# A change to a kernel

A Trainium2 kernel in raw Bass. Each change is traced through the code before it is run; then its result is given, and at the end why.

## The inputs

From the reference program:

~~~python
D_MODEL = 1024
BATCH = 1
SEQ = 256
DEPTH = 2
D_MIX = D_MODEL
SB_HEAD_DIM = 64
SB_HEADS = (D_MIX // 2) // SB_HEAD_DIM
SB_WIDTH = SB_HEADS * SB_HEAD_DIM
SB_BLOCK = 128
GLA_HEADS = 4
GLA_DV = (D_MIX // 2) // GLA_HEADS
GLA_DK = GLA_DV // 2
GLA_K_WIDTH = GLA_HEADS * GLA_DK
GLA_V_WIDTH = GLA_HEADS * GLA_DV
GLA_RANK = 16
GLA_GATE_NORM = 16.0
GLA_CHUNK = 64
D_IN_PROJ = 3 * SB_WIDTH + 2 * GLA_K_WIDTH + 2 * GLA_V_WIDTH + GLA_RANK
N_GROUPS = 4
EXPERTS_PER_GROUP = 8
TOP_K_IN_GROUP = 2
D_EXPERT = 256
N_MOD = 6
EPS = 1e-6
MIX_WIDTH = D_MODEL
LRU_WIDTH = MIX_WIDTH // 2
LRU_BLOCKS = 8
LRU_BLOCK_DIM = LRU_WIDTH // LRU_BLOCKS
CONV_WIDTH = 4
LRU_C = 8.0
N_HEADS = 8
HEAD_DIM = (MIX_WIDTH - LRU_WIDTH) // N_HEADS
N_KV = 2
Q_PER_KV = N_HEADS // N_KV
NSA_WIDTH = N_HEADS * HEAD_DIM
KV_WIDTH = N_KV * HEAD_DIM
N_BRANCHES = 3
CMP_BLOCK = 32
CMP_STRIDE = 16
SEL_BLOCK = 64
SEL_TOPN = 16
WINDOW = 512
Q_BLOCK = 128
FORCE_BONUS = 1e4
NEG = -1e30
PEER_HEADS = 8
def setup_inputs(seed=0):
    out = dict(first_inputs(seed))
    for name, value in second_inputs(seed + 1).items():
        if name != "x":
            out[name + "_2"] = value
    return out
def setup_inputs(seed=0):
    import zlib
    import numpy as np
    out = dict(_drawn_inputs(seed))
    spreads = {}
    factors = {'norm_mix': 2.733,
     'b_gk': 2.932,
     'q_gain': 8.0,
     'k_gain': 4.769,
     'gla_gain': 4.872,
     'b_router_grp': 11.707,
     'b_router_exp': 3.533,
     'lru_ba_2': 28.909,
     'lru_bx_2': 8.0,
     'cmp_pos_k_2': 30.392,
     'cmpk_b1_2': 48.414,
     'cmpk_b2_2': 64.0,
     'cmp_pos_v_2': 4.316,
     'cmpv_b1_2': 6.258,
     'cmpv_b2_2': 4.376,
     'gn_lru_g_2': 14.565,
     'gn_nsa_g_2': 15.355}
    for name, (base, spread) in spreads.items():
        noise = np.random.default_rng([zlib.crc32(name.encode()), seed]).standard_normal(out[name].shape)
        drawn = base * np.exp(spread * noise) if base else spread * noise
        out[name] = __import__('jax').numpy.asarray(drawn.astype(out[name].dtype))
    for name, factor in factors.items():
        out[name] = (out[name] * factor).astype(out[name].dtype)
    return out
~~~

## The kernel

This version passes the check below. Parts that the changes do not touch are left out, as marked.

~~~python
import itertools
import math
from contextlib import ExitStack
import numpy as np
import concourse.bass as bass
from concourse import mybir
F32 = mybir.dt.float32
U32 = mybir.dt.uint32
F32R = mybir.dt.float32r
ACT = mybir.ActivationFunctionType
ALU = mybir.AluOpType
AX = mybir.AxisListType
P = 128
D = 1024
KT = D // P
# ... lines 16 to 18 left out
NMOD = 6
# ... lines 20 to 37 left out
RING = 4
RING_AT = 32768
ARENA = RING_AT + 13824
TMW = 2 * NKV * HD + NH * 3
W1_IN, W1_OUT = 24, 8
LN_BANK = (6, 0)
W1_ORDER = [*range(16), *range(20, 24), *range(16, 20), *range(24, 32)]
ADA_FIRST, ADA_REST = 2 * KT, (NMOD - 2) * KT
ADA_RING, ADA_AT, ADA_HEAD = 6, 29440, 10
MOE_PAIRS = 3 * (NE - EPG)
MOE_RAW = 6
BIG_TILES = 2
TILES = BIG_TILES + NG - 1
SLOTS_N = TILES * P
W2_IN, W2_OUT, W2_Q = 20, 8, 16
P_ORDER = [0, 1, 4, 5, 8, 9, 6, 7, 2, 3]
W2_ORDER = [*(2 * j + q for j in P_ORDER for q in range(2)), *range(W2_IN, W2_IN + W2_OUT)]
OUT_BANK = (4, 5, 0, 1)
EARLY, EARLY_1, LATE = 36, 16, 4
GDEEP = 6
PEER_SLOTS = 2 * PK - EARLY
PEER_STEP = 4
def moe_units():
    units, turn = [], 0
    for j in range(EPG):
        for tile in range(BIG_TILES):
            units.append((turn, 0, j, tile))
        turn += 1
        if j < EPG // 2:
            for s in range(4 * j, 4 * j + 4):
                units.append((turn, 1 + s // EPG, s % EPG, BIG_TILES + s // EPG))
                turn += 1
        else:
            units.append((turn, NG - 1, 2 * (j - EPG // 2), TILES - 1))
            turn += 1
    return units
MU = moe_units()
NU = len(MU)
MU_LAST = {turn: u for u, (turn, _, _, _) in enumerate(MU)}
# ... lines 77 to 82 stand in the diff
        order += [(turn + 2, p) for turn, last in MU_LAST.items() for p in range(2) if u == last and turn + 2 in MU_OF]
        order += [(turn + 2, 2) for turn, last in MU_LAST.items() if u == last + 3 and turn + 2 in MU_OF]
    return order
RT_PE = {"logits": 1, "tokens": 2, "ranks": 3, "tokens_1": 4, "gather": 5, "shares": 11, "selT": 12, "out": 13}
RT_N = 16
GA_N = 6
RT_DVE = {"group": 1, "order": 2, "select": 4, "top": 5, "shares": 6, "cw": 7}
def load_order(order):
    order = list(order)
    for turn in SHARED:
        rest = [pair for pair in order if pair not in ((turn, 0), (turn, 1))]
        at = max(rest.index((turn - 2, 2)) + 1, order.index((turn, 1)) - 1)
        order = rest[:at] + [(turn, 0), (turn, 1)] + rest[at:]
    return order
LOAD_ORDER = load_order(split_order())
MOE_ORDER = [pair for pair in split_order() if pair[0] not in SHARED]
assert MOE_ORDER == [pair for pair in LOAD_ORDER if pair[0] not in SHARED]
MOE_AT = {pair: n for n, pair in enumerate(MOE_ORDER)}
assert len(MOE_ORDER) == MOE_PAIRS
def _layout(items):
    at, out = 0, {}
    for name, n in items:
        out[name] = (at, n)
        at += n
    return out, at
CST, CST_N = _layout([
    ("ident", P), ("ones", P), ("headblk", P), ("sufneg", P), ("negones", P), ("glamask", P), ("iota", P), ("anyc", TT),
])
TAB, TAB_N = _layout([("sbmask", 384), ("alibi0", NH * P), ("alibi1", NH * T), ("alibic", TT * NH * NCP)])
C1, C1_N = _layout([
    ("norm_mix", 8), ("norm_ffn", 8), ("b_ada", 48), ("b_gk", 2), ("q_gain", 1), ("k_gain", 1), ("gla_gain", 1),
])
C2, C2_N = _layout([
    ("b_in", W2_IN), ("conv_w", 16), ("conv_b", LT), ("lru_ba", LT), ("lru_bx", LT), ("lam", LT), ("gn_lru", LT),
    ("gn_nsa", LT), ("ln1_g", 8), ("ln1_b", 8), ("ln2_g", 8), ("ln2_b", 8), ("b1k", 1), ("b1v", 1), ("b2k", 1),
    ("pos_k", CB // 2), ("pos_v", CB // 2),
])
CMPW = 16 * HD
X2, X2_N = _layout([("w1k", CMPW), ("w1v", CMPW), ("w2k", 2 * HD), ("w2v", HD), ("wa", LT * P), ("wx", LT * P)])
SEMS = """x_load cst_load col_load row_load slot_done ada_used ada_acc ada_ps csilu pair_evac x_ready x_part norm_sq
# ... lines 123 to 130 left out
def program(nc, a, out, plan=None, dumps=None):
    plan = plan or [("mix", 0), ("moe", 0), ("mix", 1), ("moe", 1), ("nsa", 0), ("peer", 0), ("nsa", 1), ("peer", 1)]
    ctx = ExitStack()
    with ctx:
        def sb(name, shape, dt=F32):
            return ctx.enter_context(nc.sbuf_tensor(name, shape, dt))
        S = {n: ctx.enter_context(nc.semaphore(n)) for n in SEMS}
# ... lines 138 to 161 left out
        mods = sb("mods", [P, DEPTH, NMOD * KT])
# ... lines 163 to 167 left out
        def c1(l, name, j=0, n=None):
            o, m = C1[name]
            return col1[:, l, o + j:o + (m if n is None else j + n)]
        def c2(l, name, j=0, n=None):
            o, m = C2[name]
            return col2[:, l, o + j:o + (m if n is None else j + n)]
# ... lines 174 to 187 left out
        ADA = area([("ring", (3, D)), ("acc", (NMOD, D))], RING_AT + 4 * SLOT)
        ADA_SLOT = [ADA["ring"][:, n] for n in range(3)] + [arena[:, ADA_AT + D * n:ADA_AT + D * n + D] for n in range(3)]
        M = area([
            ("qk", (8, T)), ("qkn", (8, T)), ("gqk", (4, T)), ("gr", (4, T)), ("sbv", (TT, 512)), ("gv", (TT, 512)),
            ("sq", (8, T)), ("rsq", (8, T)), ("z0", (4 * 384,)), ("e0", (4 * 384,)), ("z1", (4 * 384,)), ("e1", (4 * 384,)),
            ("wglr", (KT, RANK)), ("gk2", (2 * P,)), ("glr", (T,)), ("rs", (T,)), ("mixT", (KT, T)),
# ... lines 194 to 261 left out
        def slot_base():
            at, got = 0, {}
            for k, l in plan:
                got[k, l] = at
                at += {"mix": W1_IN + W1_OUT, "moe": 0, "nsa": W2_IN + W2_OUT, "peer": W2_Q + EARLY + PEER_SLOTS}[k]
            return got, at
        BASE, _ = slot_base()
# ... lines 269 to 280 left out
        SIDX = {s: i for i, s in enumerate(plan)}
        TABS = {s: i for i, s in enumerate([s for s in plan if s[0] in ("mix", "nsa")])}
        SPLIT, at = {}, 0
        for k, l in plan:
            SPLIT[k, l] = at
            at += {"peer": PEER_SLOTS}.get(k, 0)
# ... lines 287 to 317 left out
        def _(sp):
# ... lines 319 to 381 left out
            for q, (kind, l) in enumerate(plan):
# ... lines 383 to 385 left out
                if kind == "mix":
                    if l == 0:
                        sp.wait_ge(S["ada_used"], ADA_HEAD)
                    for j in range(W1_IN + W1_OUT):
# ... lines 390 to 408 left out
        def _(pool):
# ... lines 410 to 468 left out
        def _(act):
            A = nc.scalar.activation
            def root(s, rs, bank, eps):
                act.wait_ge(S["norm_ss"], SIDX[s] + 1)
                A(rs, PS[:, bank, 0:T], ACT.Ln, scale=1.0 / D, bias=eps)
# ... lines 474 to 496 left out
            def mix(l):
                s, n0, p0 = ("mix", l), BASE["mix", l], PAIR["mix", l]
# ... lines 499 to 503 left out
                def evac(j):
                    act.wait_ge(S["slot_done"], n0 + 2 * j + 2)
                    A(dst[j], PS[:, (p0 + j) % 4, :].rearrange("p (a b) -> p a b", b=T), ACT.Copy).then_inc(S["pair_evac"], 1)
# ... lines 507 to 566 left out
                for g in range(2):
                    act.wait_ge(S["pv_mm"], 2 * l + g + 1)
                    A(M["mixT"][:, 2 * g:2 * g + 2], PS[:, 5 + g, :].rearrange("p (a b) -> p a b", b=T), ACT.Copy).then_inc(S["outa_ev"], 1)
            def moe(l):
# ... lines 571 to 581 left out
                def gathered(n):
                    act.wait_ge(S["rt_pe"], RT_N * l + RT_PE["gather"] + n)
                    at, src, plain = gathered_part(n)
                    if plain is not None:
# ... lines 586 to 655 left out
            def nsa(l):
                n0, p0, s = BASE["nsa", l], PAIR["nsa", l], SIDX["nsa", l]
# ... lines 658 to 669 left out
                def exps(u):
                    nh, nk, _ = unit_heads(u)
# ... lines 672 to 684 left out
                def rms(q, bank):
                    act.wait_ge(S["g_ss"], 2 * l + q + 1)
                    A(N["rs"][:, T * q:T * q + T], PS[:, bank, 0:T], ACT.Ln, scale=1.0 / 512, bias=LN_EPS)
# ... lines 688 to 748 left out
            def peer(l):
                n0, p0 = BASE["peer", l], PAIR["peer", l]
                for j in range(PH + 1):
                    if j < PH:
                        act.wait_ge(S["slot_done"], n0 + 2 * j + 2)
                        A(Q["pq"][:, 2 * j:2 * j + 2], bank_pair((p0 + j) % 4), ACT.Copy).then_inc(S["pair_evac"], 1)
# ... lines 755 to 802 left out
                n0 += EARLY
                def step(i, first):
                    for j in range(PEER_STEP):
                        for c in range(2):
                            split_hi(("peer", l), EARLY + 2 * j + c, i, 2)
                        act.wait_ge(S["slot_done"], n0 + 1 if first and j == 0 else n0 + 2 * (PEER_STEP * i + j))
                        act.wait_ge(S["pw_ok"], PK * l + EARLY + PEER_STEP * i + j - 1)
                        A(pb[:, j % 2], PS[:, 4 + j, 0:T], ACT.Copy).then_inc(S["up_lo"], 1)
                        act.wait_ge(S["up_sum"], (PK - EARLY) * l + PEER_STEP * i + j + 1)
                        A(pb[:, j % 2], pb[:, j % 2], ACT.Gelu_apprx_tanh).then_inc(S["gelu_ok"], 1)
                step(0, True)
                with act.Fori(1, (PK - EARLY) // PEER_STEP) as i:
                    step(i, False)
                act.wait_ge(S["slot_done"], BASE_SPLIT["peer", l] + PEER_SLOTS)
                for q in range(2):
                    for t in range(TT):
                        last = A(L_["y"][:, t, 512 * q:512 * q + 512], PS[:, 2 * t + q, :], ACT.Copy)
                    last.then_inc(S["y2_ev"], 1)
                layer_norm(l, 1)
            act.wait_ge(S["col_load"], 48)
            A(csil[:], ccol[:], ACT.Silu).then_inc(S["csilu"], 1)
            fns = {"mix": mix, "moe": moe, "nsa": nsa, "peer": peer}
            for kind, l in plan:
                fns[kind](l)
        @block.vector
        def _(dve):
            V = nc.vector
            def ada(l, n0, n1):
                for n in range(l * (ADA_FIRST + ADA_REST) + n0, l * (ADA_FIRST + ADA_REST) + n1):
                    _, k, m = ada_step(n)
                    dve.wait_ge(ada_ready[n % ADA_RING], 16 * (n // ADA_RING + 1))
                    if k == 0:
                        V.tensor_scalar(ADA["acc"][:, m], ADA_SLOT[n % ADA_RING], csil[:, k:k + 1], None, ALU.mult).then_inc(S["ada_used"], 1)
                    else:
                        if m <= 2 or n == l * (ADA_FIRST + ADA_REST) + n0:
                            dve.drain()
                        V.scalar_tensor_tensor(ADA["acc"][:, m], ADA_SLOT[n % ADA_RING], csil[:, k:k + 1], ADA["acc"][:, m],
                                               ALU.mult, ALU.add).then_inc(S["ada_used"], 1)
                    if n - l * (ADA_FIRST + ADA_REST) + 1 in (KT, ADA_FIRST, ADA_FIRST + ADA_REST):
# ... lines 842 to 848 stand in the diff
                    if m0 <= 3 * q + 1 < m1:
                        V.scalar_tensor_tensor(ga[:, q], mod[:, 24 * q + 8:24 * q + 16], 1.0, c1(l, name), ALU.add, ALU.mult)
                dve.drain()
            def norm(s, rs):
                dve.wait_ge(S["norm_rs"], SIDX[s] + 1)
                for k in range(KT):
                    last = V.tensor_tensor(h[:, k], x[:, k], rs, ALU.mult)
                    if SIDX[s]:
                        last.then_inc(S["scaled"], 1)
            def split_lo(s, n, i=0, per=0):
                m = BASE_SPLIT[s] + n
                dve.wait_ge(S["hi_done"], SPLIT[s] + n + 1 + RING * per * i)
                V.tensor_tensor(w_lo[:, m % RING], ring[:, m % RING], w_hi[:, m % RING].bitcast(F32), ALU.subtract)\
                    .then_inc(S["lo_done"], 1)
            def mix(l):
                s, n0, p0 = ("mix", l), BASE["mix", l], PAIR["mix", l]
                if l == 0:
                    dve.wait_ge(S["csilu"], 1)
                    ada(0, 0, KT)
                    norm(s, M["rs"])
                    ada(0, KT, ADA_FIRST)
                    ada_mod(0, 0, 2, 6)
                    dve.drain().then_inc(S["scaled"], KT)
                else:
                    norm(s, M["rs"])
                rest = iter(range(ADA_FIRST, ADA_FIRST + ADA_REST))
                def ada_part(n):
                    got = list(itertools.islice(rest, n))
                    ada(l, got[0], got[-1] + 1)
                ada_part(4)
                dve.wait_ge(S["gl_ln"], l + 1)
                b0, b1 = G["b0"], G["b1"]
                V.scalar_tensor_tensor(b1.rearrange("p (q c) t -> p q (c t)", q=2), G["gy"], 0.0,
                                       b0.rearrange("p (q c) t -> p q (c t)", q=2), ALU.min, ALU.subtract)
                dve.drain()
                V.tensor_scalar(b0, b1, 1.0 / 16.0, None, ALU.mult)
                d, src, dst = 1, b0, b1
                while d < CHUNK:
                    dve.drain()
# ... lines 888 to 890 left out
                assert src is b0
# ... lines 892 to 900 left out
                dve.wait_ge(S["pair_evac"], p0 + 6)
# ... lines 902 to 916 left out
                    dve.wait_ge(S["ln_ok"], 2 * l + g + 1)
                    V.scalar_tensor_tensor(M[f"e{g}"], M[f"z{g}"], 0.0, M[f"e{g}"], ALU.max, ALU.add).then_inc(S["lf_ok"], 1)
                def argument(g):
                    b = 4 - 4 * g
                    dve.wait_ge(S["suf_mm"], 2 * l + g + 1)
                    V.tensor_tensor(M[f"z{g}"], PS[:, b:b + 3, :].rearrange("p a b -> p (a b)"), M[f"z{g}"], ALU.add).then_inc(S["arg_ok"], 1)
                dve.wait_ge(S["tab_load"], 16 * (TABS["mix", l] + 1))
                masked(0)
                ada_part(3)
                log_fail(0)
                masked(1)
                ada_part(2)
                argument(0)
                log_fail(1)
                ada_part(2)
                dve.wait_ge(S["sc_mm"], l + 1)
                V.tensor_tensor(G["sc"], PS[:, 4:6, :].rearrange("p a (b c) -> p (a b) c", c=P),
                                cc("glamask").unsqueeze(1).to_broadcast([P, 8, P]), ALU.mult).then_inc(S["sc_ok"], 1)
                argument(1)
                dve.wait_ge(S["kv_mm"], l + 1)
                st = G["st"]
                for c in range(NCH - 1):
                    for hh in range(GH):
                        o, q = GDK * (hh % 2), hh // 2
                        b, c0 = 6 - 2 * (c % 2), T * (c // 2)
                        kv = PS[o:o + GDK, b, c0 + P * q:c0 + P * q + P]
                        if c == 0:
                            last = V.tensor_copy(st[o:o + GDK, 0, hh], kv)
                        else:
                            last = V.scalar_tensor_tensor(st[o:o + GDK, c, hh], st[o:o + GDK, c - 1, hh],
                                                          G["eb"][o:o + GDK, 4 * q + c, CHUNK - 1:CHUNK], kv, ALU.mult, ALU.add)
                    if c < NCH - 2:
                        dve.drain()
                last.then_inc(S["states"], 1)
                ada_part(4)
                dve.wait_ge(S["o_rs"], l + 1)
                dve.wait_ge(S["grs"], l + 1)
                o2 = M["qk"][:, 0:4]
# ... lines 955 to 962 stand in the diff
                        last = V.scalar_tensor_tensor(x[:, k], PS[:, (p0 + 8 + j) % 4, T * q:T * q + T],
                                                      mods[:, l, 16 + k:17 + k], x[:, k], ALU.mult, ALU.add)
                    last.then_inc(S["pair_evac"], 1)
                    if l == 0:
                        ada(1, 5 * j, min(5 * j + 5, ADA_FIRST))
                dve.drain().then_inc(S["x_ready"], 1)
            def moe(l):
                norm(("moe", l), E["rs"])
                lg, sc = E["lg"], E["sc"]
                V.memset(lg[:, :, NG:8], NEG)
                V.memset(E["cnt"], -1.0)
                dve.wait_ge(S["rt_pe"], RT_N * l + RT_PE["logits"])
                rt = PS[:, 6, 0:TT * 64].rearrange("p (a b) -> p a b", b=64)
                V.tensor_copy(lg[:, :, 0:NG], rt[:, :, 0:NG])
                V.tensor_copy(lg[:, :, 8:8 + NE], rt[:, :, NG:NG + NE])
                dve.drain()
                for t in range(TT):
                    V.max(E["gm8"][:, t], lg[:, t, 0:8])
                dve.drain()
                for t in range(TT):
                    V.max_index(gi[:, t], E["gm8"][:, t], lg[:, t, 0:8])
                V.tensor_scalar(sc[:, :, 0:1], E["gm8"][:, :, 0:1], -1.0, None, ALU.mult)
                dve.drain()
                V.tensor_copy(E["gf"], gi[:])
                dve.drain()
                io = lambda n: cc("iota")[:, 0:n].unsqueeze(1).to_broadcast([P, TT, n])
                V.tensor_tensor(E["oh"], io(NG), E["gf"][:, :, 0:1].to_broadcast([P, TT, NG]), ALU.is_equal).then_inc(S["rt_dve"], 1)
                def token_rest(t):
                    dve.wait_ge(S["tok_hi"], TT * l + t + 1)
                    V.tensor_tensor(tok_lo[:, t], PS[:, 2 * t:2 * t + 2, :].rearrange("p a b -> p (a b)"), tok_hi[:, t].bitcast(F32),
                                    ALU.subtract).then_inc(S["tok_lo"], 1)
                token_rest(0)
                dve.wait_ge(S["rt_pe"], RT_N * l + RT_PE["ranks"])
                iota, bf, base = cc("iota"), E["bf"], E["base"]
                V.scalar_tensor_tensor(E["cnt"][:, 0:NG], iota[:, 0:NG], -0.125, PS[:, 6, 264:264 + NG], ALU.mult, ALU.add)
                dve.drain()
                V.max(E["cmax"], E["cnt"])
                dve.drain()
                V.max_index(bi[:], E["cmax"], E["cnt"])
                dve.drain()
                V.tensor_copy(bf, bi[:])
                dve.drain()
                V.tensor_scalar(first[:], bf[:, 0:NG], float(EPG), None, ALU.mult).then_inc(S["rt_dve"], 1)
                for i in range(1, NG):
                    V.tensor_scalar(base[:, i - 1], iota[:, 0:NG], bf[:, i:i + 1], float(P * (BIG_TILES + i - 1)), ALU.is_equal, ALU.mult)
                dve.drain()
                V.tensor_tensor(base[:, 0], base[:, 0], base[:, 1], ALU.add)
                dve.drain()
                V.tensor_tensor(base[:, 2], base[:, 2], base[:, 0], ALU.add)
                dve.drain()
                V.tensor_tensor(E["pr"], PS[:, 6, 256:264].rearrange("p (a b) -> p a b", b=NG),
                                base[:, 2].unsqueeze(1).to_broadcast([P, TT, NG]), ALU.add)
                dve.drain()
                V.tensor_tensor(E["pr"], E["pr"], E["oh"], ALU.mult)
                dve.drain()
                V.tensor_reduce(E["pos"], E["pr"], AX.X, ALU.add)
                dve.drain()
                for t in range(TT):
                    V.scalar_tensor_tensor(E["posm"][:, t], iota[:, 0:TILES], -float(P), E["pos"][:, t].to_broadcast([P, TILES]),
                                           ALU.mult, ALU.add)
                dve.drain()
                dve.wait_ge(S["rt_pe"], RT_N * l + RT_PE["tokens_1"])
                for t in range(TT):
                    V.tensor_tensor(sel[:, t, 0:TILES - 1], iota.unsqueeze(1).to_broadcast([P, TILES - 1, P]),
                                    E["posm"][:, t, 0:TILES - 1].unsqueeze(2).to_broadcast([P, TILES - 1, P]), ALU.is_equal)
                    V.tensor_tensor(sel[:, t, TILES - 1].rearrange("p (a b) -> p a b", b=P // 2),
                                    iota[:, 0:P // 2].unsqueeze(1).to_broadcast([P, 2, P // 2]),
                                    E["posm"][:, t, TILES - 1:TILES].unsqueeze(2).to_broadcast([P, 2, P // 2]), ALU.is_equal)\
# ... lines 1031 to 1037 stand in the diff
                                    lg[:, t, 8:8 + NE].rearrange("p (g e) -> p g e", g=NG), ohb, ALU.mult)
                dve.drain()
                for t in range(TT):
                    V.tensor_reduce(E["sel"][:, t], E["tmp"][:, t].rearrange("p (g e) -> p e g", g=NG), AX.X, ALU.add)
                dve.drain()
                for t in range(TT):
                    V.max(E["m8"][:, t], E["sel"][:, t])
                dve.drain()
                for t in range(TT):
                    V.max_index(ii[:, t], E["m8"][:, t], E["sel"][:, t])
                V.tensor_tensor(sc[:, :, 3:4], E["m8"][:, :, 1:2], E["m8"][:, :, 0:1], ALU.subtract)
                dve.drain()
                V.tensor_copy(E["if"], ii[:]).then_inc(S["rt_dve"], 1)
                def gathered(n):
                    dve.wait_ge(S["ga_hi"], GA_N * l + n + 1)
                    at, src, _ = gathered_part(n)
                    V.tensor_tensor(hg_lo[:, at[0], at[1]], src, hg_hi[:, at[0], at[1]].bitcast(F32), ALU.subtract).then_inc(S["ga_lo"], 1)
                def weights_lo(turn, p):
                    n = MOE_AT[turn, p]
                    for q in range(2):
                        m = 2 * n + q
                        dve.wait_ge(S["mo_hi"], 2 * MOE_PAIRS * l + m + 1)
                        hi, lo = (dn_hi[:, turn % 2, q], dn_lo[:, turn % 2, q]) if p == 2 else \
                            (gu_hi[:, turn % 2, 2 * p + q], gu_lo[:, turn % 2, 2 * p + q])
                        V.tensor_tensor(lo, raw[:, m % MOE_RAW], hi.bitcast(F32), ALU.subtract).then_inc(S["mo_lo"], 1)
                gathered(0)
                gathered(1)
                weights_lo(0, 0)
                weights_lo(0, 1)
                gathered(2)
                gathered(3)
                gathered(4)
                dve.wait_ge(S["rt_exp"], l + 1)
                V.tensor_scalar(sc[:, :, 4:5], sc[:, :, 2:3], 1.0, None, ALU.add)
                dve.drain()
                V.tensor_tensor(sc[:, :, 4:5], sc[:, :, 4:5], sc[:, :, 1:2], ALU.mult)
                dve.drain()
                V.reciprocal(sc[:, :, 5:6], sc[:, :, 4:5])
                dve.drain()
# ... lines 1077 to 1142 left out
            def nsa(l):
                n0, p0 = BASE["nsa", l], PAIR["nsa", l]
# ... lines 1145 to 1166 left out
                for j in range(2):
                    dve.wait_ge(S["pair_evac"], p0 + j + 1)
# ... lines 1169 to 1199 left out
                def highest(u):
                    br, t, par = UNITS[u]
                    nh, nk, _ = unit_heads(u)
# ... lines 1203 to 1211 left out
                def shares(u):
                    br, t, par = UNITS[u]
                    nh, nk, _ = unit_heads(u)
# ... lines 1215 to 1221 left out
                def windows(q, name):
                    dve.wait_ge(S["pair_evac"], p0 + 7 + q)
# ... lines 1224 to 1278 left out
                dve.wait_ge(S["pair_evac"], p0 + 10)
# ... lines 1280 to 1296 left out
            def peer(l):
                n0 = BASE_SPLIT["peer", l]
                v, iu, wk = Q["v"], Q["iu"], Q["wk"]
                def top16(rows):
                    for val, _, src, _ in rows:
# ... lines 1302 to 1307 left out
                    for val, _, _, work in rows:
                        V.max(val[:, 8:16], work)
                    dve.drain()
                    for val, idx, _, work in rows:
# ... lines 1312 to 1391 left out
                        b = PEER_STEP * i + (EARLY + j)
                        for c in range(2):
                            split_lo(("peer", l), EARLY + 2 * j + c, i, 2)
                        f = pb[:, j % 2]
                        dve.wait_ge(S["up_lo"], (PK - EARLY) * l + PEER_STEP * i + j + 1)
                        V.tensor_tensor(f, f, PS[:, 4 + j, T:2 * T], ALU.add).then_inc(S["up_sum"], 1)
                        dve.wait_ge(S["gelu_ok"], PK * l + b + 1)
                        dve.wait_ge(S["slot_done"], n0 + j - 1 if first and j < 2 else n0 + 2 * (PEER_STEP * i + j) - 1)
                        g = GT[:, b] if isinstance(b, int) else GT[:, bass.ds(b, 1)].rearrange("p b t -> p (b t)")
                        V.tensor_tensor(f, f, g, ALU.mult)
                        dve.drain()
                        share(f, j)
                step(0, True)
                with dve.Fori(1, (PK - EARLY) // PEER_STEP) as i:
                    step(i, False)
                dve.wait_ge(S["slot_done"], BASE_SPLIT["peer", l] + PEER_SLOTS - 1)
                V.tensor_tensor(x[:], x_hi.bitcast(F32), x_lo.bitcast(F32), ALU.add)
                dve.drain()
                for j in range(4):
                    dve.wait_ge(S["y2t"], 4 * l + j + 1)
                    V.scalar_tensor_tensor(x[:, 2 * j:2 * j + 2], x[:, 2 * j:2 * j + 2], ALPHA,
                                           PS[:, 4 + j, :].rearrange("p (b c) -> p b c", c=T), ALU.mult, ALU.add).then_inc(S["z2_ok"], 1)
                dve.drain()
                layer_norm(l, 1)
            fns = {"mix": mix, "moe": moe, "nsa": nsa, "peer": peer}
            dve.wait_ge(S["cst_load"], 16)
            for kind, l in plan:
                fns[kind](l)
        @block.tensor
        def _(pe):
            mm = nc.tensor.matmul
            def mm3(dst, w, m, start, stop):
                mm(dst, w[0], m[0], start=start, stop=False)
                mm(dst, w[0], m[1], start=False, stop=False)
                return mm(dst, w[1], m[0], start=False, stop=stop)
            def filler(n, bank):
                for _ in range(n):
                    mm(PS[:, bank, 0:P], ident, ones, start=True, stop=True)
            def wait_split(s, m, i=0, per=0):
# ... lines 1431 to 1448 stand in the diff
                    for q in range(2):
                        s = n0 + 2 * j + q
                        wait_slot(pe, s)
                        for k in range(KT):
                            if ready and j + q == 0:
# ... lines 1454 to 1460 stand in the diff
                    s = n0 + i
                    wait_slot(pe, s)
                    for q in range(2):
                        for t in range(TT):
                            last = mm(PS[:, 3 + 4 * t, :], h[:, 2 * i + q, P * t:P * t + P], ring[:, s % RING, 512 * q:512 * q + 512],
                                      start=i + q == 0, stop=i == 3 and q == 1)
                    last.then_inc(S["slot_done"], 1)
            def mix(l):
                s, n0, p0 = ("mix", l), BASE["mix", l], PAIR["mix", l]
                for j in range(4):
                    squares(s, M["sq"], j)
                if l == 0:
                    ada_cols(0, 0, 1, 6)
                    ada_cols(0, 1, 2, 6)
                pe.wait_ge(S["aux1_load"], 32 * (l + 1))
                for k in range(KT):
                    pe.wait_ge(S["chunk_ok"], KT * SIDX[s] + k + 1)
                    last = mm(PS[0:RANK, 4, 0:T], M["wglr"][:, k], h[:, k], start=k == 0, stop=k == KT - 1)
                last.then_inc(S["glr_mm"], 1)
                q_, k_, v_ = M["qkn"][:, 0:4], M["qkn"][:, 4:8], M["sbv"]
                def scores(g):
                    b = 4 - 4 * g
                    def near(par):
                        for i in (par, par + 2):
                            o, t = SBD * par, 2 * g + i // 2
                            last = mm(PS[:, b + par, T * (i // 2):T * (i // 2) + T], k_[o:o + SBD, t, 0:P], q_[o:o + SBD, t, :], start=True, stop=True)
                        return last
                    def far(par):
                        for i in (par, par + 2):
                            o, t = SBD * par, 2 * g + i // 2
                            last = mm(PS[:, b + 2, P * (2 * par + i // 2):P * (2 * par + i // 2) + P], k_[o:o + SBD, t, P:T], q_[o:o + SBD, t, P:T],
                                      start=True, stop=True)
                        return last
                    far(0).then_inc(S["z_mm"], 1)
                    near(1)
                    near(0)
                    pe.wait_ge(S["z_mm"], 2 * (2 * l + g) + 1)
                    far(1).then_inc(S["z_mm"], 1)
# ... lines 1499 to 1516 left out
                for j in pairs(n0, p0, 8, h):
# ... lines 1518 to 1536 left out
                pe.wait_ge(S["pair_evac"], p0 + 7)
                scores(1)
                suffix(0)
                pe.wait_ge(S["pair_evac"], p0 + 8)
# ... lines 1541 to 1543 left out
                for hh in range(GH):
                    o, q = GDK * (hh % 2), hh // 2
                    for t in range(TT):
                        r = 4 * (hh % 2) + hh // 2 * 2 + t
                        last = mm(PS[:, 4 + r // 4, P * (r % 4):P * (r % 4) + P], G["ki"][o:o + GDK, q, P * t:P * t + P],
                                  G["qd"][o:o + GDK, q, P * t:P * t + P], start=True, stop=True)
                last.then_inc(S["sc_mm"], 1)
                suffix(1)
                pe.wait_ge(S["gv_ev"], l + 1)
                pe.wait_ge(S["sc_ok"], l + 1)
                for c in range(NCH - 1):
                    r0, t = CHUNK * (c % 2), c // 2
                    b, c0 = 6 - 2 * (c % 2), T * (c // 2)
                    for hh in range(GH):
                        o, q = GDK * (hh % 2), hh // 2
                        last = mm(PS[o:o + GDK, b, c0 + P * q:c0 + P * q + P],
                                  G["kend"][r0:r0 + CHUNK, 2 * t + q, o:o + GDK], M["gv"][r0:r0 + CHUNK, t, GDV * hh:GDV * hh + GDV],
                                  start=True, stop=True)
                last.then_inc(S["kv_mm"], 1)
                token_major(n0 + 20, 0, 2)
                pe.wait_ge(S["states"], l + 1)
                pe.wait_ge(S["arg_ok"], 2 * l + 2)
                for hh in range(GH):
                    o, q = GDK * (hh % 2), hh // 2
                    for t in range(TT):
                        r = 2 * hh + t
                        b, c0 = r // 4, P * (r % 4)
                        chunks = [c for c in (2 * t, 2 * t + 1) if c]
                        rs = 4 * (hh % 2) + hh // 2 * 2 + t
                        mm(PS[:, b, c0:c0 + P], M["gv"][:, t, GDV * hh:GDV * hh + GDV], G["sc"][:, rs], start=True, stop=False)
                        for c in chunks:
                            last = mm(PS[:, b, c0 + CHUNK * (c % 2):c0 + CHUNK * (c % 2) + CHUNK], G["st"][:, c - 1, hh],
                                      G["qd"][:, q, CHUNK * c:CHUNK * c + CHUNK], start=False, stop=c == chunks[-1])
                last.then_inc(S["o_mm"], 1)
                token_major(n0 + 20, 2, 4)
                pe.wait_ge(S["o_sq"], l + 1)
                for b in range(2):
                    last = mm(PS[:, 1 + b, :], ones, M["rsq"][:, 2 * b:2 * b + 2], start=True, stop=True)
                last.then_inc(S["o_ss"], 1)
# ... lines 1583 to 1596 stand in the diff
                for k in range(KT):
                    dst = PS[:, k // 2, T * (k % 2):T * (k % 2) + T]
                    for tile in range(BIG_TILES):
                        for part in (yb_hi, yb_lo):
                            mm(dst, part[:, tile, P * k:P * k + P], selT[:, tile],
                               start=k % 2 == 0 and tile == 0 and part is yb_hi, stop=False, skip_group_check=True)
                    for i in range(NG - 2):
                        pe.wait_ge(S["ys_ev"], 2 * l + i + 1)
                        mm(dst, ysm[:, i, P * k:P * k + P], selT[:, BIG_TILES + i].bitcast(F32), start=False, stop=False, skip_group_check=True)
            def moe(l):
# ... lines 1607 to 1613 stand in the diff
                    return nc.tensor.transpose(PS[:, 2 * t + k // 4, P * (k % 4):P * (k % 4) + P], h[:, k, P * t:P * t + P], ident)
                for k in range(KT):
                    pe.wait_ge(S["chunk_ok"], KT * SIDX[s] + k + 1)
                    for t in range(TT):
                        last = mm(PS[:, 6, 64 * t:64 * t + NG + NE], h[:, k, P * t:P * t + P], E["wr"][:, k], start=False, stop=k == KT - 1,
                                  skip_group_check=True)
                    if k < KT - 1:
                        turn_token(0, k)
                last.then_inc(S["rt_pe"], 1)
                turn_token(0, KT - 1).then_inc(S["rt_pe"], 1)
                pe.wait_ge(S["rt_dve"], 7 * l + RT_DVE["group"])
                oh = E["oh"]
                both = oh.rearrange("p a b -> p (a b)")
                mm(PS[:, 6, 256:256 + 2 * NG], ones, both, start=True, stop=False, skip_group_check=True)
                mm(PS[:, 6, 256:256 + 2 * NG], cc("sufneg"), both, start=False, stop=False, skip_group_check=True)
                for c0 in (256 + NG, 256 + 2 * NG):
                    mm(PS[:, 6, c0:c0 + NG], ones, oh[:, 0], start=False, stop=False, skip_group_check=True)
                mm(PS[:, 6, 256 + 2 * NG:256 + 3 * NG], ones, oh[:, 1], start=False, stop=True, skip_group_check=True).then_inc(S["rt_pe"], 1)
                for k in range(KT):
# ... lines 1633 to 1640 stand in the diff
                    for p, part in enumerate((tok_hi, tok_lo)):
                        for t in range(TT):
                            if n == 0:
                                pe.wait_ge(S["rt_dve"], 7 * l + RT_DVE["select"] - 1 + t)
                                pe.wait_ge(S["tok_lo" if p else "tok_hi"], TT * l + t + 1)
                            for i, k in enumerate(range(ks.start, ks.stop)):
                                if n < 2:
                                    dst = PS[:, k // 2, T * (k % 2):T * (k % 2) + T]
                                else:
                                    dst = PS[:, (4, 0, 2, 4)[n - 2] + i, 0:SLOTS_N - T]
                                first_ = p == 0 and t == 0 and (n >= 2 or k % 2 == 0)
                                last = mm(dst, part[:, t, P * k:P * k + P], sel[:, t, tiles], start=first_, stop=p == 1 and t == TT - 1,
                                          skip_group_check=True)
                    last.then_inc(S["rt_pe"], 1)
                gather(0)
                gather(1)
                pe.wait_ge(S["rt_dve"], 7 * l + RT_DVE["top"])
                gather(2)
                pe.wait_ge(S["ga_lo"], GA_N * l + 1)
                gather(3)
                pe.wait_ge(S["ga_lo"], GA_N * l + 2)
                gather(4)
                filler(12, 7)
                u0 = NU * l
                def hidden_ready(u):
                    if MU[u][0] in SHARED:
                        pe.wait_ge(S["hht_hi"], u0 + u + 1)
                    else:
                        pe.wait_ge(S["hht_lo"], (NU - len(SHARED)) * l + len([v for v in MU[:u + 1] if v[0] not in SHARED]))
                for u in range(NU + 2):
                    if u < NU:
                        turn, place, e, tile = MU[u]
                        b, c0 = turn % 2, P * tile
                        if u == 0:
                            pe.wait_ge(S["ga_lo"], GA_N * l + 2)
                        elif turn in SHARED:
                            pe.wait_ge(S["pair_gu"], 16 * 8 * (len(SHARED) * l + SHARED[turn] + 1))
                        else:
                            pe.wait_ge(S["mo_lo"], 2 * (MOE_PAIRS * l + MOE_AT[turn, 1] + 1))
# ... lines 1680 to 1692 left out
                        for p0, p1 in () if turn in SHARED else ((0, 1), (1, 2)) if u == 0 else ((0, 2),):
                            if u == 0:
                                pe.wait_ge(S["mo_lo"], 2 * (MOE_PAIRS * l + MOE_AT[turn, p0] + 1))
                            for k in range(KT):
                                w = (gu_hi[:, b, 2 * p0:2 * p1, P * k:P * k + P], gu_lo[:, b, 2 * p0:2 * p1, P * k:P * k + P])
                                last = mm3(dst[:, 2 * p0:2 * p1], (hg_hi[:, k, c0:c0 + P], hg_lo[:, k, c0:c0 + P]), w, k == 0, k == KT - 1)
# ... lines 1699 to 1764 left out
            def nsa(l):
                n0, p0, s = BASE["nsa", l], PAIR["nsa", l], SIDX["nsa", l]
# ... lines 1767 to 1816 left out
                def scores(u):
                    br, t, par = UNITS[u]
                    nh, nk, _ = unit_heads(u)
                    b = unit_bank(u)
                    pe.wait_ge(S["pair_evac"], p0 + 5 + br)
# ... lines 1822 to 1852 left out
                def sums(q, bank):
                    pe.wait_ge(S["g_sq"], 2 * l + q + 1)
                    for t in range(LT):
                        last = mm(PS[:, bank, 0:T], ones, N["sq"][:, 4 * q + t], start=t == 0, stop=t == LT - 1)
# ... lines 1857 to 1865 left out
                for i in range(W2_IN):
                    j, q = i // 2, i % 2
                    if q == 0 and p0 + j >= 2:
                        pe.wait_ge(S["pair_evac"], p0 + j - 1)
# ... lines 1870 to 1908 left out
                pe.wait_ge(S["pair_evac"], p0 + 10)
# ... lines 1910 to 1929 left out
                filler(9, 2)
            def peer(l):
                n0, p0, s = BASE["peer", l], PAIR["peer", l], SIDX["peer", l]
                def scores(hd):
                    pe.wait_ge(S["pair_evac"], p0 + hd + 1)
# ... lines 1935 to 1941 left out
                for j in pairs(n0, p0, W2_Q // 2, x, ("peer", l)):
# ... lines 1943 to 2027 left out
                if l + 1 < DEPTH:
                    filler(9, 2)
# ... lines 2030 to 2044 left out
    before = np.where(i < j, 0.0, NEG)
# ... lines 2046 to 2066 left out
def _tiles(w):
    L, _, n = w.shape
    return w.reshape(L, KT, P, n // P, P).transpose(0, 3, 2, 1, 4).reshape(L, n // P, P, SLOT)
def _rows(w):
    L = w.shape[0]
# ... lines 2072 to 2074 left out
def kernel(**inputs):
# ... lines 2076 to 2078 left out
    L = DEPTH
# ... lines 2080 to 2149 left out
~~~

## The check

Each version is built for the chip and then run in the instruction-level simulator with its race detector on. The run must end, and the outputs must be finite and agree with the reference within bounds. A version can fail by a data race, a semaphore race, a deadlock, NaN or inf, wrong values, a read of memory that it has not written, or a refusal by the build. The simulator fills memory that was never written with NaN and refuses most reads of bytes that still belong to an earlier tile. The race detector takes semaphore waits and drains, with what follows from them, as order. Queue order serves between TensorE's matmuls and transposes, except in the row-tile case below; on another engine it does not order a compute instruction's write after an earlier compute instruction's read, whatever the distance. It also counts as data races, when nothing orders them, two engines on one PSUM bank and 32-partition quadrant, reads included; two matmuls from different row tiles of one tiling mode into one bank and quadrant; and two Pool instructions in which different Q7 cores both read or both write the same 16 partitions, the cores being counted from each operand's start partition. A wait on an engine's compute instruction covers its earlier compute instructions. Most reads of SBUF or PSUM bytes last written under another tensor's name are refused, padding included.

## Change 1, to the kernel above

~~~diff
--- before.py
+++ after.py
@@ -77,6 +77,7 @@
 MU_OF = {turn: (place, e) for turn, place, e, _ in MU}
 SHARED = {turn: n for n, turn in enumerate(turn for turn, (place, _) in MU_OF.items() if place == NG - 1)}
 SPLIT_EXPERTS = len(MU_OF) - len(SHARED)
+ADA_CALLS = [(0, 1), (0, 2), (0, 3), (0, NMOD), (1, 1), (1, 2), (1, 3), (1, NMOD)]
 def split_order():
     order = [(0, 0), (0, 1), (0, 2), (1, 0), (1, 1), (1, 2)]
     for u in range(NU + 3):
@@ -842,7 +843,7 @@
                         dve.drain().then_inc(S["ada_acc"], 1)
             def ada_mod(l, m0, m1, bank):
                 mod, ga = mods[:, l], gas[:, l]
-                dve.wait_ge(S["ada_ps"], 3 * l + min(m1, 3))
+                dve.wait_ge(S["ada_ps"], ADA_CALLS.index((l, m1)) + 1)
                 V.tensor_tensor(mod[:, KT * m0:KT * m1], PS[:, bank, KT * m0:KT * m1], c1(l, "b_ada", KT * m0, KT * (m1 - m0)), ALU.add)
                 dve.drain()
                 for q, name in ((0, "norm_mix"), (1, "norm_ffn")):
@@ -955,8 +956,10 @@
                 V.scalar_tensor_tensor(o2, o2, c1(l, "gla_gain"), M["rsq"][:, 4:8], ALU.mult, ALU.mult)
                 dve.drain()
                 V.tensor_tensor(M["mixT"][:, 4:8], o2, M["gr"], ALU.mult).then_inc(S["mixb_ok"], 1)
-                ada_mod(l, 2, NMOD, 7)
+                ada_mod(l, 2, 3, 4)
                 for j in range(4):
+                    if j == 2:
+                        ada_mod(l, 3, NMOD, 5)
                     dve.wait_ge(S["slot_done"], n0 + W1_IN + 2 * j + 2)
                     for q in range(2):
                         k = 2 * j + q
@@ -1031,7 +1034,7 @@
                         .then_inc(S["rt_dve"], 1)
                 token_rest(1)
                 if l == 0:
-                    ada_mod(1, 0, 2, 5)
+                    ada_mod(1, 0, 2, 4)
                 for t in range(TT):
                     ohb = E["oh"][:, t].unsqueeze(2).to_broadcast([P, NG, EPG])
                     V.tensor_tensor(E["tmp"][:, t].rearrange("p (g e) -> p g e", g=NG),
@@ -1431,18 +1434,23 @@
                 pe.wait_ge(S["lo_done"], SPLIT[s] + m - BASE_SPLIT[s] + 1 + RING * per * i)
             def parts(m, c0, c1):
                 return w_hi[:, m % RING, c0:c1], w_lo[:, m % RING, c0:c1]
-            def ada_cols(l, m0, m1, bank):
+            def ada_steps(l, m0, m1, bank):
                 pe.wait_ge(S["ada_acc"], 3 * l + min(m1, 3))
                 for j in range(KT * m0, KT * m1):
                     last = mm(PS[:, bank, j:j + 1], ADA["acc"][:, j // KT, P * (j % KT):P * (j % KT) + P], ones[:, 0:1], start=True, stop=True)
-                last.then_inc(S["ada_ps"], 1)
+                    if j == KT * m1 - 1:
+                        last.then_inc(S["ada_ps"], 1)
+                    yield j
+            def ada_cols(l, m0, m1, bank):
+                for _ in ada_steps(l, m0, m1, bank):
+                    pass
             def squares(s, sq, j, bank=7):
                 pe.wait_ge(S["norm_sq"], 4 * SIDX[s] + j + 1)
                 for k in (2 * j, 2 * j + 1):
                     last = mm(PS[:, bank, 0:T], ones, sq[:, k], start=k == 0, stop=k == KT - 1)
                 if j == 3:
                     last.then_inc(S["norm_ss"], 1)
-            def pairs(n0, p0, n, rhs, ready=None):
+            def pairs(n0, p0, n, rhs, ready=None, between=None):
                 for j in range(n):
                     if p0 + j >= 4:
                         pe.wait_ge(S["pair_evac"], p0 + j - 3)
@@ -1454,7 +1462,11 @@
                                 wait_x(pe, ready, k)
                             last = mm(PS[:, (p0 + j) % 4, T * q:T * q + T], ring[:, s % RING, P * k:P * k + P], rhs[:, k],
                                       start=k == 0, stop=k == KT - 1)
+                            if between and k < KT - 1:
+                                next(between.get(2 * j + q, iter(())), None)
                         last.then_inc(S["slot_done"], 1)
+                        for _ in between.get(2 * j + q, ()) if between and (2 * j + q + 1) not in between else ():
+                            pass
                     yield j
             def token_major(n0, i0, i1):
                 for i in range(i0, i1):
@@ -1583,14 +1595,15 @@
                 pe.wait_ge(S["sbv_ev"], l + 1)
                 heads(0)
                 heads(1)
-                ada_cols(l, 2, NMOD, 7)
                 pe.wait_ge(S["outa_ev"], 2 * (l + 1))
                 pe.wait_ge(S["mixb_ok"], l + 1)
-                for j in pairs(n0 + W1_IN, p0 + 8, 4, M["mixT"]):
+                rest = ada_steps(l, 3, NMOD, 5)
+                between = {0: ada_steps(l, 2, 3, 4), 1: rest, 2: rest, 3: rest}
+                if l == 0:
+                    between[7] = ada_steps(1, 0, 1, 4)
+                for j in pairs(n0 + W1_IN, p0 + 8, 4, M["mixT"], between=between):
                     if j:
                         squares(("moe", l), E["sq"], j - 1)
-                if l == 0:
-                    ada_cols(1, 0, 1, 5)
                 squares(("moe", l), E["sq"], 3)
             def scatter_first(l):
                 pe.wait_ge(S["yb_lo"], (BIG_TILES + 1) * l + BIG_TILES)
@@ -1607,7 +1620,7 @@
                 s = ("moe", l)
                 pe.wait_ge(S["rt_load"], 16 * (l + 1))
                 pe.wait_ge(S["row_load"], 16)
-                filler(12, 4)
+                filler(12, 5)
                 for t in range(TT):
                     mm(PS[:, 6, 64 * t:64 * t + NG + NE], ones[0:1, :], row[:, l, 0:NG + NE], start=t == 0, stop=False, skip_group_check=True)
                 def turn_token(t, k):
@@ -1633,8 +1646,8 @@
                     last = turn_token(1, k)
                 last.then_inc(S["rt_pe"], 1)
                 if l == 0:
-                    ada_cols(1, 1, 2, 5)
-                filler(6, 4)
+                    ada_cols(1, 1, 2, 4)
+                filler(6, 5)
                 def gather(n):
                     ks, cols = gathered_part(n)[0]
                     tiles = slice(0, BIG_TILES) if n < 2 else slice(BIG_TILES, TILES)
~~~

### Trace

1. The diff, hunk by hunk:
- `ADA_CALLS` is new: eight (layer, m1) pairs, used as ordinals for `ada_ps`.
- `ada_mod` waits for `ADA_CALLS.index((l, m1)) + 1` instead of `3 * l + min(m1, 3)`.
- The DVE mix tail splits `ada_mod(l, 2, NMOD, 7)` into `(l, 2, 3, 4)` before the output loop and `(l, 3, NMOD, 5)` at j == 2. Banks become 4 and 5.
- The DVE moe part reads layer 1's first two groups from bank 4 instead of 5.
- `ada_cols` becomes the generator `ada_steps` plus a wrapper that exhausts it. `pairs` gains `between`, with a `next` inside the k loop and a flush after each slot.
- The PE mix tail spreads the column matmuls over the eight output slots through `between`.
- The PE moe fillers move from bank 4 to 5, and `ada_cols(1, 1, 2)` moves from 5 to 4.

2. Ordinals in `ADA_CALLS`. (0,1)=1, (0,2)=2, (0,3)=3, (0,6)=4, (1,1)=5, (1,2)=6, (1,3)=7, (1,6)=8. Intended PE call order: `ada_cols(0,0,1,6)`, `ada_cols(0,1,2,6)`, steps(0,2,3), steps(0,3,6), steps(1,0,1), `ada_cols(1,1,2,4)`, steps(1,2,3), steps(1,3,6). The two lists match if every call increments exactly once.

3. Does each `pairs` call without `between` still work? With None, `if between and k < KT - 1` is false. The flush parses as `(between.get(...)) if (between and ...) else ()`, so the condition is tested first and `.get` is never called on None. Those calls are unchanged.

4. Slot 0 by hand (j=0, q=0), l=0. `between[0]` is `ada_steps(0, 2, 3, 4)`, with eight columns j = 16..23. `next` is called for k = 0..6, seven times.
- First trip: waits `ada_acc >= 3`, emits column 16 and yields.
- Middle trip, k=3: column 19.
- Last trip, k=6: column 22.

The eighth column, 23, carries the increment: `if j == KT * m1 - 1: last.then_inc(S["ada_ps"], 1)`, where KT*3-1 = 23.

5. Does the flush emit column 23? It runs only if `(2 * j + q + 1) not in between`. For slot 0 that asks whether 1 is missing from `between`. Key 1 is present (`1: rest`), so the loop iterates over `()`. Slot 1 looks up `rest`, a different generator. Nothing resumes the generator of slot 0 afterwards. Column 23 of bank 4 is never written and its increment never exists.

6. `rest`, the other generator. `ada_steps(0, 3, NMOD, 5)` has 24 columns, 24..47. Slots 1, 2 and 3 take 7 each, 21 in all. At slot 3, key 4 is absent, so the flush emits columns 45, 46 and 47 with the increment. This one is whole. The condition suits a generator shared over consecutive keys; it does not suit two different ones side by side.

7. Slot 7 (j=3, q=1), l=0. `between[7]` = `ada_steps(1, 0, 1, 4)`: seven `next` calls, then key 8 is absent, so column 7 is flushed and `ada_ps` is incremented.

8. Values of `ada_ps` as PE issues them: 1 and 2 from the head of mix 0, 3 from `rest` at slot 3, 4 from slot 7. The intended value at that point is 5.

9. Does DVE hang already in mix 0? `ada_mod(0, 2, 3, 4)` waits for 3, met by `rest`. It reads columns 16..23 of bank 4. Column 23 holds an older result, since `scores(0)` near/far and the GLA scores wrote bank 4 under the same `PS`. That is stale data rather than never-written bytes, and it makes one column of `mods` (the mix gate for k=7) wrong. Then j=0 and j=1 run, with `ada(1, 0, 5)` and `ada(1, 5, 10)`; the step at n = KT raises `ada_acc` to 4. At j == 2 `ada_mod(0, 3, NMOD, 5)` waits for 4.

10. Can PE reach slot 7 while DVE stands at j == 2? `pairs` j=3 waits `pair_evac >= p0 + 8`, the eight projection evacuations, already required earlier. The squares run after the j=1 and j=2 bodies are for indices 0 and 1, whose x chunks DVE updated in j=0 and j=1; the lines producing `norm_sq` are left out, but nothing printed ties these to DVE's j=2. `squares(2)` comes only after slot 7. `ada_steps(1, 0, 1, 4)` waits `ada_acc >= 3 + 1 = 4`, met. So `ada_ps` reaches 4 and DVE continues. Mix 0 appears able to end.

11. Bank 4 between DVE's read of columns 16..23 and the slot 7 write of columns 0..7: the PE wait for `ada_acc` 4 covers the earlier DVE `ada_mod`, because the increment sits on a drain behind it. Bank 5's first `rest` write comes after `outa_ev >= 2 * (l + 1)`, which covers ACT's reads of banks 5 and 6. The output pairs use banks 0..3. The bank moves in mix 0 raise no conflict here.

12. moe(0). PE runs `ada_cols(1, 1, 2, 4)`: it waits `ada_acc >= 5`, reached by DVE's `ada(1, 15, 16)` at j=3, and increments `ada_ps` to 5. It then issues `filler(6, 5)`, `gather(0)` and `gather(1)`, and stops at `pe.wait_ge(S["rt_dve"], 7 * l + RT_DVE["top"])`, which is 5.

13. DVE in moe(0): after `token_rest(1)` it calls `ada_mod(1, 0, 2, 4)`, which waits `ada_ps >= index((1, 2)) + 1 = 6`. The value is 5. The fifth `rt_dve` increment is on `V.tensor_copy(E["if"], ii[:])`, after this wait in DVE's own stream. The next `ada_ps` increment would come from PE's mix(1), behind the rt_dve wait. Each side waits on the other for ever.

14. Could another increment rescue it? `ada_ps` is incremented in the printed code only in `ada_steps`. The omitted PE lines between the gathers and mix(1) lie behind the blocked wait anyway. Under the old formula the wait here would have asked for 3*1+2 = 5; the new ordinal makes the missing increment fatal.

15. Remaining places. The moe fillers in bank 5 follow `squares(("moe", l), E["sq"], 3)`, which depends on DVE's later x update and so comes after the bank 5 read at j == 2. `ada_cols(1, 1, 2, 4)` writes bank 4 columns 8..15, after the bank 4 transposes of token 1's chunks have begun. Token 1's chunks use banks 2..3 (`2 * t + k // 4` gives banks 2 and 3), so there is no overlap.

16. Weighing. The lost eighth column gives a wrong gate column first, but that shows only in an output the run never produces. The cycle DVE `ada_ps >= 6` against PE `rt_dve >= 5` in moe(0) follows on every schedule. The forecast is a deadlock.

Verdict before the run: it deadlocks (chance of passing: 2 in 100).

### Result

The version deadlocked.

~~~text
DeadlockException: Deadlock detected!
simulate(): machine quiescent with 53 timeline(s) still parked — deadlock:
  core 0 I-12579: parked on SemWait { wait: SyncWait { sync_type: semaphore, id: 156, ant_name: Some("rt_dve"), wait_mode: sem_ge_imm, wait_value: Some(5), wait_reg: None }, receive_overhead_ns: 29 }
  core 0 I-12598: 
~~~

## Trying a fix

Steps 5 and 13 found it: the parked `rt_dve` wait for 5 is the tensor engine's `top` wait; the message is cut after I-12598. A repair must flush slot 0's generator when slot 1 holds a different one, hence an identity test in `pairs`.

~~~diff
--- before.py
+++ after.py
@@ -1466,5 +1466,5 @@
                                 next(between.get(2 * j + q, iter(())), None)
                         last.then_inc(S["slot_done"], 1)
-                        for _ in between.get(2 * j + q, ()) if between and (2 * j + q + 1) not in between else ():
+                        for _ in between.get(2 * j + q, ()) if between and between.get(2 * j + q + 1) is not between.get(2 * j + q) else ():
                             pass
                     yield j
~~~

Slot 0 now flushes column 23 with its increment; `rest` still flushes only after slot 3. `ada_ps` then runs 3, 4, 5, 6 through moe(0) and 7, 8 in mix(1), matching `ADA_CALLS`. Printed accesses to banks 4 and 5 stay ordered. The remaining risk is a left-out wait on `ada_ps` that still counts three per layer, or a left-out user of either bank; a pass is more likely. Chance of passing: 82 in 100.

The patched version passed the check.

The pass confirms that the identity test restores column 23 with its `ada_ps` increment and that the cycle is gone; the patched version was not run on a chip. The patch cures the fault, adds no wait and gives up none of the change. The forecast's risk of a left-out wait that still counts three `ada_ps` increments per layer did not show in the run. The printed code shows no other flush to mend. The message names no engine: the parked wait for 5 fits the tensor engine's `top` wait, but left-out lines of another engine may hold a wait for the same count.

## Why change 1 failed

The rule that decides the case comes from the code: a generator whose last item carries an increment that others wait for must be run to its end, and here nothing resumes it once its slot gives way to another generator. A key in `between` says that the next slot has one, not that it is the same one. Before the change, `ada_cols` was a plain loop that always reached its last column. A chip would hang too, as the same waits can never be met (not run).

The trace in hindsight. The forecast was right, by the real cause. Steps 4, 5, 8, 12 and 13 decide it and hold.

Four small slips. Step 1: "spreads the column matmuls over the eight output slots" is false: the keys are 0, 1, 2, 3 and, for l == 0, 7, so five slots at most. Step 9: "`scores(0)` near/far and the GLA scores wrote bank 4" is false for far, which writes bank `b + 2` = 6; near(0) writes bank 4. The latest printed writer of column 23 is the kv matmul with c = 1. Step 9 also says that "the step at n = KT" raises `ada_acc` to 4. The code increments where the step's offset in the layer plus 1 equals `KT`, so it is the step at offset 7, still inside `ada(1, 5, 10)`. Step 15: "after the bank 4 transposes of token 1's chunks have begun" is false, since `turn_token` writes banks 2 and 3 for token 1, as the same step then says. Its conclusion of no overlap holds.

Step 9's stale gate column comes from the same lost flush, and the patched version does not have it. Step 10 rested partly on left-out `norm_sq` lines; the parked wait fits its conclusion that mix 0 ends.

To carry over. When a generator of instructions is spread over loop slots and its last item carries the semaphore increment, count the items emitted per slot. Where no later slot resumes a generator, check that the flush fires at the change to another one too, not only where the next slot has none.
